# A change to a kernel

A Trainium2 kernel in raw Bass. Each change is traced through the code before it is run; then its result is given, and at the end why.

## The inputs

From the reference program:

~~~python
D_MODEL = 1024
BATCH = 1
SEQ = 1024
DEPTH = 1
DEC_BATCH = 8
DEC_SEQ = 8
PAST_LEN = 4096
PAGE_SIZE = 128
MIX_W = D_MODEL
POOL_W = MIX_W // 2
POOL_WINDOWS = (2, 4, 8, 16)
N_POOL_GROUPS = len(POOL_WINDOWS)
POOL_GROUP_W = POOL_W // N_POOL_GROUPS
POOL_HIST = max(POOL_WINDOWS) - 1
N_HEADS = 8
V_DIM = (MIX_W - POOL_W) // N_HEADS
NOPE_DIM = 64
ROPE_DIM = 32
Q_LORA = D_MODEL // 4
KV_LORA = D_MODEL // 4
IN_W = POOL_W + Q_LORA + KV_LORA + ROPE_DIM
D_FF = 4 * D_MODEL
N_MOD = 6
ROPE_BASE = 10000.0
EPS = 1e-6
Q_BLOCK = 128
SOFTMAX_SCALE = 1.0 / math.sqrt(NOPE_DIM + ROPE_DIM)
NEG_INF = -1e30
kernel_name = "hymba_pool_mla_adaln_decode_step"
_drawn_inputs = setup_inputs
def setup_inputs(seed: int = 0) -> dict:
    key = jax.random.key(seed)
    ks = jax.random.split(key, 32)
    f32 = jnp.float32
    n_pages = PAST_LEN // PAGE_SIZE
    n_used = DEC_BATCH * n_pages
    n_phys = n_used + n_used // 4
    nrm = lambda k, shape, s: jax.random.normal(k, shape, f32) * s
    page_table = jax.random.permutation(ks[0], n_phys)[:n_used].reshape(DEC_BATCH, n_pages).astype(jnp.int32)
    return {
        "x_prompt": nrm(ks[1], (BATCH, SEQ, D_MODEL), 1.0),
        "x_sample": nrm(ks[2], (DEC_BATCH, DEC_SEQ, D_MODEL), 1.0),
        "cache_latent": nrm(ks[3], (DEPTH, n_phys, PAGE_SIZE, KV_LORA), 1.0),
        "cache_krope": nrm(ks[4], (DEPTH, n_phys, PAGE_SIZE, ROPE_DIM), 1.0),
        "state_pool": nrm(ks[5], (DEPTH, DEC_BATCH, POOL_HIST, POOL_W), 1.0),
        "page_table": page_table,
        "c_prompt": nrm(ks[6], (BATCH, D_MODEL), 1.0),
        "c_sample": nrm(ks[7], (DEC_BATCH, D_MODEL), 1.0),
        "w_mod": nrm(ks[8], (DEPTH, D_MODEL, N_MOD * D_MODEL), 0.5 * D_MODEL ** -0.5),
        "b_mod": nrm(ks[9], (DEPTH, N_MOD * D_MODEL), 0.02),
        "g_mix": 1.0 + nrm(ks[10], (DEPTH, D_MODEL), 0.05),
        "w_in": nrm(ks[11], (DEPTH, D_MODEL, IN_W), D_MODEL ** -0.5),
        "g_q": 1.0 + nrm(ks[12], (DEPTH, Q_LORA), 0.05),
        "w_uq": nrm(ks[13], (DEPTH, Q_LORA, N_HEADS, NOPE_DIM + ROPE_DIM), Q_LORA ** -0.5),
        "g_kv": 1.0 + nrm(ks[14], (DEPTH, KV_LORA), 0.05),
        "w_uk": nrm(ks[15], (DEPTH, KV_LORA, N_HEADS, NOPE_DIM), KV_LORA ** -0.5),
        "w_uv": nrm(ks[16], (DEPTH, KV_LORA, N_HEADS, V_DIM), KV_LORA ** -0.5),
        "w_pool": nrm(ks[17], (DEPTH, N_POOL_GROUPS, POOL_GROUP_W, POOL_GROUP_W), POOL_GROUP_W ** -0.5),
        "pool_scale": 1.0 + nrm(ks[18], (DEPTH, POOL_W), 0.1),
        "w_out": nrm(ks[19], (DEPTH, MIX_W, D_MODEL), MIX_W ** -0.5),
        "g_mlp": 1.0 + nrm(ks[20], (DEPTH, D_MODEL), 0.05),
        "w_up": nrm(ks[21], (DEPTH, D_MODEL, D_FF), D_MODEL ** -0.5),
        "w_down": nrm(ks[22], (DEPTH, D_FF, D_MODEL), D_FF ** -0.5),
        "g_final": 1.0 + nrm(ks[23], (D_MODEL,), 0.05),
    }
def setup_inputs(seed=0):
    import zlib
    import numpy as np
    out = dict(_drawn_inputs(seed))
    spreads = {}
    factors = {'cache_latent': 8.0,
     'cache_krope': 8.0,
     'g_q': 8.0,
     'w_uk': 2.96,
     'pool_scale': 3.03,
     'g_mlp': 2.741}
    for name, (base, spread) in spreads.items():
        noise = np.random.default_rng([zlib.crc32(name.encode()), seed]).standard_normal(out[name].shape)
        drawn = base * np.exp(spread * noise) if base else spread * noise
        out[name] = __import__('jax').numpy.asarray(drawn.astype(out[name].dtype))
    for name, factor in factors.items():
        out[name] = (out[name] * factor).astype(out[name].dtype)
    return out
~~~

## The kernel

This version passes the check below. Parts that the changes do not touch are left out, as marked.

~~~python
from contextlib import ExitStack
import concourse.bass as bass
from concourse import mybir
F32 = mybir.dt.float32
F32R = mybir.dt.float32r
I32 = mybir.dt.int32
U32 = mybir.dt.uint32
ALU = mybir.AluOpType
ACT = mybir.ActivationFunctionType
AX_X = mybir.AxisListType.X
P = 128
D = 1024
KD = D // P
TP = 1024
PT = TP // P
NB, NS = 8, 8
TS = NB * NS
T = TP + TS
TT = PT + 1
H = 8
DN, DR, DV = 64, 32, 64
DQ = DN + DR
C = 256
CC = C // P
# ... lines 25 to 27 left out
HIST = 15
PADL = 16
FF = 4096
FG = 4
PAGES = 32
WT = C + C + DR
EPS = 1e-6
NEG = -1e30
SCALE = 1.0 / (DN + DR) ** 0.5
# ... lines 37 to 39 left out
V_MIX, V_MLP, V_FIN, V_POOL = 48, 56, 64, 72
K_ID, K_MASK, K_NEW, K_COS, K_SIN, K_CNT, K_OFF, K_ALL = 0, 128, 256, 320, 608, 896, 960, 965
PT_BANKS = (0, 1, 3)
# ... lines 43 to 50 stand in the diff
WO_UNITS = 3 * KD
UP_UNITS, DOWN_UNITS = 3 * FG, 3 * KD
GROUPS = FF // (FG * P)
# ... lines 54 to 73 left out
        self.eng, self.sem, self.n = eng, sem, 0
# ... lines 75 to 78 left out
def build(nc, x_p, x_s, cache_lat, cache_kr, state, table, c_p, c_s, w_mod, b_mod, g_mix, w_in, g_q, w_uq,
# ... lines 80 to 84 left out
    def sem(name):
        if name not in sems:
            sems[name] = ctx.enter_context(nc.semaphore(name))
        return sems[name]
# ... lines 89 to 93 left out
    SM = 16512
    X0 = SM + 7936
    H0 = X0 + KD * T * 4
    R0 = H0 + 2 * KD * T * 4
    END = 229368
    def at(name, shape, dt, offset):
        n = 4
        for s in shape[1:]:
            n *= s
        assert offset + n <= END, (name, offset + n - END)
        return nc.alloc_sbuf_tensor_at(name, list(shape), dt, offset=offset)
# ... lines 105 to 113 left out
    ident = sm("ident", [P, P])
# ... lines 115 to 126 left out
    idx = sm("idx", [P, NB, 5], U32)
# ... lines 128 to 138 left out
    krn = at("krn", [P, TS], F32, gate_at + 1472)
    ident2 = at("ident2", [P, 64], F32, gate_at + 1792)
# ... lines 141 to 202 left out
    prob = at("prob", [P, 2, TP], F32, X0)
    vhl = at("vhl", [P, 2, PT, 2 * DV], F32R, X0 + 8192)
    wmod2 = at("wmod2", [P, KD, 512], F32, X0 + 16384)
    wuk_raw = at("wuk_raw", [P, CC, DN], F32, R0 + 98304)
    wuk_hi = at("wuk_hi", [P, CC, DN], F32R, R0 + 98816)
    wuk_lo = at("wuk_lo", [P, CC, DN], F32R, R0 + 99328)
    mx = at("mx", [P, 2], F32, X0 + 34304)
    nmx = at("nmx", [P, 2], F32, X0 + 34336)
    den = at("den", [P, 2], F32, X0 + 34368)
    rden = at("rden", [P, 2], F32, X0 + 34400)
    qs = at("qs", [TS, H * DQ], F32, R0 + 73728)
# ... lines 214 to 241 stand in the diff
    wo_mid = at("wo_mid", [P, 4, 2, KD * P], F32R, R0 + 32768)
    wr = at("wr", [P, 3, 2, KD * P], F32R, R0 + 67584)
    wraw = at("wraw", [P, 2, KD * P], F32, R0 + 92160)
# ... lines 245 to 253 left out
    def bank(i):
        return psa[:, 512 * i:512 * i + 512]
# ... lines 256 to 270 left out
    def norm_act(act, x_ready, between):
# ... lines 272 to 276 left out
        for b, (c0, N) in blocks():
# ... lines 278 to 285 left out
        for b, (c0, N) in blocks():
            n = PL if b == 2 else N
            for c in range(KD):
                act.wait_ge(sem("n_t"), 8 * b + c + 1)
                act.activation(hhi[:, c, c0:c0 + n], sqb[:, b % 2, c, :n], ACT.Identity,
                               bias=modT[:, M_SH1 + c, 0:1]).then_inc(sem("n_hi"), 1)
# ... lines 292 to 294 left out
        for b, (c0, N) in blocks():
# ... lines 296 to 306 left out
        for b, (c0, N) in blocks():
# ... lines 308 to 312 left out
        for b, (c0, N) in blocks():
# ... lines 314 to 316 left out
        for b, (c0, N) in blocks():
# ... lines 318 to 333 left out
    def mod_matmuls(pe, w, out, chunks=range(KD)):
        for c in chunks:
            rows = slice(32 * (c % 2), 32 * (c % 2) + 9)
# ... lines 337 to 345 left out
    def _(sp):
# ... lines 347 to 364 left out
                sp.wait_ge(sem("split"), j - 1)
# ... lines 366 to 415 left out
        for b in range(NB):
            sp.dma_start(pool_s[b, HIST - NS:HIST, :], hist_s[b * NS:b * NS + NS, :]).then_inc(sem("stored"), 16)
# ... lines 418 to 434 left out
        sp.dma_start(qs[:, :], q_scr[PT, 0:TS, :]).then_inc(sem("s4_in"), 16)
# ... lines 436 to 454 left out
        load_wo(1)
        for b in range(NB):
# ... lines 457 to 463 stand in the diff
            load_wo(n)
        for i in range(GROUPS):
# ... lines 466 to 479 left out
    def _(g):
        chain = Chain(g, sem("pool_chain"))
        def split(hi, lo, src):
            chain(g.tensor_scalar(hi, src, 1.0, 0.0, ALU.mult, ALU.add))
            return g.tensor_tensor(lo, src, hi.bitcast(F32), ALU.subtract)
# ... lines 485 to 489 left out
        def split_raw(j):
# ... lines 491 to 502 left out
            split(hi, lo, src).then_inc(sem("split"), 1)
# ... lines 504 to 510 left out
        split(wq_hi[:, :, :], wq_lo[:, :, :], wq_raw[:, :, :]).then_inc(sem("wq_split"), 1)
# ... lines 512 to 514 left out
        g.wait_ge(sem("split"), 10)
# ... lines 516 to 530 left out
        g.tensor_tensor(pc_s[:, :, HIST:], pc_s[:, :, HIST:], src_s[:, :, HIST:], ALU.subtract).then_inc(sem("split"), 1)
        g.sem_inc(sem("wuk_split"), 1)
        def split_wuk(hh):
# ... lines 534 to 536 left out
            split(wuk_hi[:, :, :], wuk_lo[:, :, :], wuk_raw[:, :, :]).then_inc(sem("wuk_split"), 1)
        def split_v(hh, slot, q):
# ... lines 539 to 543 left out
            g.tensor_tensor(lo, src, hi.bitcast(F32), ALU.subtract).then_inc(sem("v_split"), 1)
# ... lines 545 to 548 left out
        def heads(i, last):
            for u in range(2):
                hh = 2 * i + u
                more = not (last and u)
                for t in range(PT):
                    n = (t + 1) * P
                    g.wait_ge(sem("rden"), 8 * hh + t + 1)
                    g.tensor_scalar(prob[:, t % 2, :n], prob[:, t % 2, :n], rden[:, t % 2:t % 2 + 1], 1.0,
                                    ALU.mult, ALU.mult).then_inc(sem("p_ready"), 1)
# ... lines 558 to 566 left out
        barrier(g, 3)
        lat_rows = cache_lat.rearrange("n (q r) c -> (n q) (r c)", r=8)
# ... lines 569 to 596 stand in the diff
            split(hi, lo, raw_in(n)).then_inc(sem("w_split"), 1)
        def split_up(i, f):
            if FG * i + f == 0:
                g.wait_ge(sem("at_mm"), 1)
            elif FG * i + f < 3:
# ... lines 602 to 605 left out
            split(hi, lo, raw_in(up_job(i, f))).then_inc(sem("w_split"), 1)
        def split_down(i, c):
            g.wait_ge(sem("unit_mm"), wo_unit_at(2, KD - 1) + 1 if i == 0 else down_unit_at(i - 1, 2, KD - 1) + 1)
            split(wd_hi[:, c, :], wd_lo[:, c, :], raw_in(down_job(i, c))).then_inc(sem("w_split"), 1)
# ... lines 610 to 633 stand in the diff
            for f in range(FG):
                split_up(i, f)
# ... lines 636 to 638 left out
    def _(pe):
        pe.wait_ge(sem("cst_ready"), 1)
        pe.wait_ge(sem("vec_in"), 16 * 5)
        pe.transpose(bank(6)[:, 0:NV], vrow[:, :], ident[0:NV, 0:NV])
# ... lines 643 to 692 left out
                    pe.wait_ge(sem("split"), c // 2 + 1)
# ... lines 694 to 698 left out
        U_BANKS = ((4, 5, 6), (7, 0, 1))
        for m in range(NG):
            pe.wait_ge(sem("split"), 5 + m)
# ... lines 702 to 753 left out
                pe.wait_ge(sem("split"), 10)
# ... lines 755 to 764 left out
        pe.wait_ge(sem("split"), 9)
# ... lines 766 to 800 left out
        def scores(hh, t):
            pe.wait_ge(sem("exp"), 8 * hh + t + 1)
            n = (t + 1) * P
            at0 = 2048 + 1024 * (t % 2)
# ... lines 805 to 880 left out
        for h in range(H):
            mm = pe.transpose(bank(4)[0:DQ, h * TS:h * TS + TS], qs[:, h * DQ:h * DQ + DQ], ident[0:TS, 0:TS])
        mm.then_inc(sem("qsT_mm"), 1)
        pe.transpose(bank(7)[0:64, 0:NS], mask_new[:, :], ident[0:NS, 0:NS]).then_inc(sem("mask_mm"), 1)
        pe.wait_ge(sem("wukT_ev"), 4)
        pe.wait_ge(sem("qsT_ev"), 1)
        for c in range(CC):
            for h in range(H):
                mm = pe.matmul(bank(5 + c)[:, h * TS:h * TS + TS], wukT[:, h, c * P:c * P + P],
                               qsT[0:DN, h * TS:h * TS + TS], start=True, stop=True)
# ... lines 891 to 983 stand in the diff
            return bank(u % BANKS)
        def wo_unit(p, n):
            u = wo_unit_at(p, n)
# ... lines 987 to 993 stand in the diff
                pe.wait_ge(sem("w_split"), n + 1)
            wh, wl = wo(n)
# ... lines 996 to 1041 left out
        def turn_half(p, j, half, out):
            t = TILES_OF[p][j]
            n = tile_rows(t)
            pe.wait_ge(sem("x_scaled"), KD * p + 4 * half + 4)
# ... lines 1046 to 1061 stand in the diff
        pe.wait_ge(sem("wuv_in"), 16)
        pe.wait_ge(sem("oT_ev"), NB)
        for h in range(H):
            rows = slice((h % 2) * DV, (h % 2) * DV + DV)
            at0 = 4 * TS + h // 2 * TS
            for c in range(CC):
                mm = pe.matmul(bank(7)[rows, at0:at0 + TS], wuv_all[:, c, h * DV:h * DV + DV],
                               oT[:, c, h, :, :].rearrange("p b s -> p (b s)"), start=(c == 0), stop=(c == CC - 1))
# ... lines 1070 to 1077 left out
        for i in range(GROUPS):
# ... lines 1079 to 1082 left out
            for p in range(3):
                for n in range(KD):
# ... lines 1085 to 1089 left out
                    if last and p >= 1 and n >= 2:
                        j, half = (n - 2) // 2, n % 2
# ... lines 1092 to 1106 left out
    def _(act):
        chain = Chain(act, sem("act_chain"))
        act.wait_ge(sem("c_copied"), 1)
        act.activation(cE[:, :, :], cT[:, :, :], ACT.Exp, scale=-1.0).then_inc(sem("c_exp"), 1)
# ... lines 1111 to 1137 left out
        for t in range(TT):
            n = tile_rows(t)
            act.wait_ge(sem("tok_mm"), t + 1)
            for half in range(2):
                chain(act.activation(junk[:n, :], bank(2 * (t % 2) + half)[:n, 0:C], ACT.Square,
                                     accum_out=ssq[:n, t, half:half + 1]))
            act.activation(rsq[:n, t, :], ssq[:n, t, :], ACT.Sqrt, bias=eps[:n, :], scale=1.0 / C)\
               .then_inc(sem("tok_root"), 1)
        U_BANKS = ((4, 5, 6), (7, 0, 1))
        for m in range(NG):
            act.wait_ge(sem("u_mm"), 3 * (m + 1))
            for b, (c0, N) in blocks():
                n = PL if b == 2 else N
                ev = act.activation(ue_p[:, m, PADL + c0:PADL + c0 + n], bank(U_BANKS[m % 2][b])[:, 0:n], ACT.Copy)
# ... lines 1152 to 1154 left out
            ev = act.activation(ue_s[:, m, :, HIST:],
# ... lines 1156 to 1168 left out
                act.wait_ge(sem("split"), 11)
# ... lines 1170 to 1193 left out
        act.wait_ge(sem("split"), 10)
        act.activation(hist_p[:, :], bank(4)[0:HIST, :], ACT.Copy).then_inc(sem("hist_new"), 1)
        pool_in_hi(3)
        for g in range(NG):
# ... lines 1198 to 1202 left out
            for b, (c0, N) in blocks():
                act.activation(cat[:, g, c0:c0 + N], bank(U_BANKS[g % 2][b])[:, 0:N], ACT.Copy,
                               scale=vecT[:, V_POOL + g:V_POOL + g + 1]).then_inc(sem("pool_ev"), 1)
# ... lines 1206 to 1228 left out
        def out_lo(hh, w):
            act.wait_ge(sem("pv_mm"), 2 * hh + w + 5)
            act.wait_ge(sem("o_sum"), 2 * hh + w + 1)
            act.activation(o_lo[:, w, :], bank(2 + w)[DV:P, :], ACT.Copy).then_inc(sem("o_lo_done"), 1)
        def exponentials(hh, t):
            n = (t + 1) * P
            act.wait_ge(sem("neg"), 8 * hh + t + 1)
            act.activation(prob[:, t % 2, 0:n], psa[:, 2048 + 1024 * (t % 2):2048 + 1024 * (t % 2) + n],
                           ACT.Exp, bias=nmx[:, t % 2:t % 2 + 1], scale=SCALE,
                           accum_out=den[:, t % 2:t % 2 + 1]).then_inc(sem("exp"), 1)
        def heads(i, last):
            for u in range(2):
                hh = 2 * i + u
                group = 0
                for t in range(PT):
# ... lines 1244 to 1247 left out
                    if t == 4:
                        act.wait_ge(sem("mod_mm"), hh + 5)
                        act.activation(modrow[0:9, 0, :], bank(2)[0:9, :], ACT.Copy)
                        act.activation(modrow[32:41, 0, :], bank(2)[32:41, :], ACT.Copy).then_inc(sem("mod_row"), 1)
# ... lines 1252 to 1269 left out
        for k in range(4):
            act.wait_ge(sem("wukT_mm"), k + 1)
# ... lines 1272 to 1337 stand in the diff
                act.activation(hhi[:, c, c0:c0 + N], cat[:, c, c0:c0 + N], ACT.Copy).then_inc(sem("cat_hi"), 1)
        cat_high(0)
# ... lines 1340 to 1344 left out
        chain(act.activation(cat[:, 4:8, TP:T], bank(7)[:, 4 * TS:8 * TS].rearrange("p (k n) -> p k n", k=4), ACT.Copy))
# ... lines 1346 to 1351 left out
        def root(p):
# ... lines 1353 to 1356 left out
            act.activation(rr1[:, :N], bank(7)[:, :N], ACT.Sqrt, bias=eps[:, :], scale=1.0 / D).then_inc(sem("n_root"), 1)
        def norm_high(p):
            c0, N = BLOCKS[ORDER[p]]
            base = 25 + (0, 8, 17)[p]
            if ORDER[p] == 2:
                act.wait_ge(sem("n_t"), base + 1)
                act.activation(hhi[:, :, TP:T], cat[:, :, TP:T], ACT.Copy).then_inc(sem("n_hi"), 1)
# ... lines 1364 to 1419 left out
    def _(v):
        chain = Chain(v, sem("dve_chain"))
        tt = v.tensor_tensor
# ... lines 1423 to 1442 left out
        def modulate(n0, src):
            rows = slice(n0, n0 + 4)
# ... lines 1445 to 1545 left out
        v.wait_ge(sem("split"), 10)
# ... lines 1547 to 1568 left out
        def turned_lo(hh, t, group):
            for j0 in range(0, t + 1, 4):
# ... lines 1571 to 1573 left out
                tt(ptb_lo[:, j0:j0 + nb, cols],
                   bank(PT_BANKS[group % 3])[:, 0:nb * P].rearrange("p (k n) -> p k n", k=nb),
                   ptb_hi[:, j0:j0 + nb, cols].bitcast(F32), ALU.subtract).then_inc(sem("pt_lo"), 1)
                group += 1
            return group
        def one_over_sum(hh, t):
            v.wait_ge(sem("exp"), 8 * hh + t + 3)
            v.reciprocal(rden[:, t % 2:t % 2 + 1], den[:, t % 2:t % 2 + 1]).then_inc(sem("rden"), 1)
# ... lines 1582 to 1585 left out
        def maximum(hh, t):
# ... lines 1587 to 1590 left out
            v.tensor_scalar(nmx[:, s], mx[:, s], -SCALE, 0.0, ALU.mult, ALU.add).then_inc(sem("neg"), 1)
        def heads(i, last):
            for u in range(2):
# ... lines 1594 to 1614 left out
                tt(modT[:, bass.ds(16 + 4 * hh, 4), 0:9], bank(2)[:, 0:36].rearrange("p (m n) -> p m n", m=4),
                   vecT[:, bass.ds(16 + 4 * hh, 4)].unsqueeze(2).to_broadcast([P, 4, 9]), ALU.add)\
# ... lines 1617 to 1623 left out
            heads(i, False)
        heads(H // 2 - 1, True)
# ... lines 1626 to 1683 stand in the diff
                v.wait_ge(sem("oT_mm"), b)
            v.tensor_scalar(o_b[:, :], bank(6)[:, 0:C], srd[:, :], 1.0, ALU.mult, ALU.mult).then_inc(sem("o_b"), 1)
        def keep_out(b):
            v.wait_ge(sem("oT_mm"), b + 1)
            for c in range(CC):
# ... lines 1689 to 1707 stand in the diff
            v.wait_ge(sem("cat_hi"), KD * p + c + 1)
            tt(hlo[:, c, c0:c0 + N], cat[:, c, c0:c0 + N], hhi[:, c, c0:c0 + N].bitcast(F32), ALU.subtract)\
                .then_inc(sem("cat_lo"), 1)
        def residual(u, p, n, m):
# ... lines 1712 to 1716 left out
            elif u >= BANKS:
                v.wait_ge(sem("unit_ev"), u - BANKS + 1)
            if ORDER[p] == 2:
                new = xT[:, n, TP:T].rearrange("p (b s) -> p b s", b=NB)
# ... lines 1721 to 1724 left out
            v.scalar_tensor_tensor(out=xT[:, n, c0:c0 + N], in0=out[:, 0:N], scalar=modT[:, n + m, 0:1],
                                   in1=xT[:, n, c0:c0 + N], op0=ALU.mult, op1=ALU.add).then_inc(sem("unit_ev"), 1)
        def add_squares(p):
# ... lines 1728 to 1732 left out
            tt(s[:, 0, :], s[:, 0, :], s[:, 1, :], ALU.add).then_inc(sem("n_sum"), 1)
        def norm_low(p):
# ... lines 1735 to 1738 left out
            if ORDER[p] == 2:
                sample_scale(v, chain, cat[:, :, TP:T], xT[:, :, TP:T], rr1[:, PL:PL + TS], A2, M_SH2).then_inc(sem("n_t"), 1)
                N, base = PL, base + 1
            def scale_x(c):
                v.scalar_tensor_tensor(out=cat[:, c, c0:c0 + N], in0=xT[:, c, c0:c0 + N], scalar=A2[:, c, 0:1],
                                       in1=rr1[:, :N], op0=ALU.mult, op1=ALU.mult).then_inc(sem("n_t"), 1)
            scale_x(0)
            if ORDER[p] == 2:
                v.wait_ge(sem("n_hi"), base)
                tt(hlo[:, :, TP:T], cat[:, :, TP:T], hhi[:, :, TP:T].bitcast(F32), ALU.subtract)
            for c in range(KD):
                if c + 1 < KD:
                    scale_x(c + 1)
                v.wait_ge(sem("n_hi"), base + c + 1)
                v.scalar_tensor_tensor(out=hlo[:, c, c0:c0 + N], in0=cat[:, c, c0:c0 + N], scalar=modT[:, M_SH2 + c, 0:1],
                                       in1=hhi[:, c, c0:c0 + N].bitcast(F32), op0=ALU.add, op1=ALU.subtract)\
                 .then_inc(sem("h_ready"), 1)
        normalise5(NB - 2)
        sums5(NB - 1)
        for c in range(KD):
            cat_low(0, c)
        keep_out(NB - 2)
        normalise5(NB - 1)
        keep_out(NB - 1)
        scaled(A2, M_SC2, V_MLP)
        for c in range(KD):
            cat_low(1, c)
# ... lines 1766 to 1776 left out
        def relu_low(i, k, f, p):
# ... lines 1778 to 1781 left out
            tt(out, out, g_relu[:, f, c0:c0 + N], ALU.mult).then_inc(sem("g_sq"), 1)
            v.wait_ge(sem("g_sq"), UP_UNITS * i + k + 1)
            v.wait_ge(sem("g_hi"), UP_UNITS * i + k + 1)
            tt(g_lo[:, f, c0:c0 + N], out, g_hi[:, f, c0:c0 + N].bitcast(F32), ALU.subtract).then_inc(sem("unit_ev"), 1)
# ... lines 1786 to 1790 left out
        def tile_inverse(p):
            v.wait_ge(sem("n_root"), 6 + p + 1)
            if p == 1:
                v.reciprocal(rr2[:, 6:10], rr2[:, 6:10])
                v.reciprocal(rr2[0:TS, 10:12], rr2[0:TS, 10:12]).then_inc(sem("n_inv"), 1)
            else:
                v.reciprocal(rr2[:, 6 * p:6 * p + 6], rr2[:, 6 * p:6 * p + 6]).then_inc(sem("n_inv"), 1)
# ... lines 1798 to 1874 left out
~~~

## The check

Each version is built for the chip and then run in the instruction-level simulator with its race detector on. The run must end, and the outputs must be finite and agree with the reference within bounds. A version can fail by a data race, a semaphore race, a deadlock, NaN or inf, wrong values, a read of memory that it has not written, or a refusal by the build. The simulator fills memory that was never written with NaN and refuses most reads of bytes that still belong to an earlier tile.

## Change 1, to the kernel above

~~~diff
--- before.py
+++ after.py
@@ -43,8 +43,8 @@
 KEYS = PAGES * P
 BLK = 512
 TILES = BLK // P
-NBLK = KEYS // BLK
-EXP_COLS = ((0, 1024), (1024, 2048), (2048, 3072), (3072, KEYS + NS))
+NPAIR = KEYS // (2 * BLK)
+HALF = KEYS // 2
 M_SH1, M_SC1, M_G1, M_SH2, M_SC2, M_G2 = (KD * j for j in range(6))
 ORDER = (0, 2, 1)
 BANKS = 7
@@ -214,28 +214,23 @@
     wuk_all = at("wuk_all", [P, CC, H * DN], F32, R0 + 76800)
     wukT = at("wukT", [DN, H, C], F32, R0 + 80896)
     qsT = at("qsT", [DQ, H * TS], F32, R0 + 89088)
-    q_hl = at("q_hl", [P, CC, NB, 2 * 64], F32R, X0)
-    qr_hl = at("qr_hl", [P, NB, 2 * 64], F32R, X0 + 8192)
-    s_sb = at("s_sb", [P, KEYS + NS], F32, X0 + 12288)
-    oT = at("oT", [P, CC, H, NB, NS], F32, X0 + 28704)
-    latn = at("latn", [P, CC, TS], F32, X0 + 32800)
-    o_b = at("o_b", [P, C], F32, X0 + 33312)
-    mx5 = at("mx5", [P, NBLK + 1], F32, X0 + 34336)
-    nmx5 = at("nmx5", [P, 1], F32, X0 + 34400)
-    den5 = at("den5", [P, len(EXP_COLS)], F32, X0 + 34432)
-    stat5 = at("stat5", [P, 2], F32, X0 + 34464)
-    sum5, srd = stat5[0:64, 0:1], stat5[:, 1:2]
-    kt_hi = at("kt_hi", [P, 2, CC, BLK], F32R, H0)
-    kt_lo = at("kt_lo", [P, 2, CC, BLK], F32R, H0 + 8192)
-    kr_t = at("kr_t", [P, 2, BLK], F32R, H0 + 16384)
-    s_lo = at("s_lo", [64, 2, BLK], F32, H0 + 16384)
-    pT = at("pT", [P, 2, 8 * 64], F32, R0 + 71680)
-    kr_hl = at("kr_hl", [P, PAGES, 2 * DR], F32R, H0 + 24576)
+    q_f = at("q_f", [P, CC, NB, 64], F32, X0)
+    qr4 = at("qr4", [P, TILES, NB, 64], F32, X0 + 4096)
+    s_sb = at("s_sb", [P, 2, HALF + NS], F32, X0 + 12288)
+    oT = at("oT", [P, CC, H, NB, NS], F32, X0 + 28736)
+    latn = at("latn", [P, CC, TS], F32, X0 + 32832)
+    o_b = at("o_b", [P, C], F32, X0 + 33344)
+    mx5 = at("mx5", [P, 2 * NPAIR + 1], F32, X0 + 34368)
+    den5 = at("den5", [P, 2 * NPAIR + 1], F32, X0 + 34432)
+    stat5 = at("stat5", [P, 4], F32, X0 + 34496)
+    max5, nmx5, sum5, srd = (stat5[:, k:k + 1] for k in range(4))
     pTn = at("pTn", [NS, 64], F32, X0 + 34528)
-    sn_lo = at("sn_lo", [64, NS], F32, X0 + 34784)
-    mask_q = at("mask_q", [P, NS], F32, X0 + 34496)
+    mask_q = at("mask_q", [64, NS], F32, X0 + 34784)
+    kt = at("kt", [P, 2, 2, CC, BLK], F32, H0)
+    kr_t = at("kr_t", [P, 2, 2, P], F32, H0 + 16384)
+    pT = at("pT", [P, 2, TILES, 2, 64], F32, R0 + 71680)
     page = at("page", [P, 2, PAGES, C], F32, R0)
-    pkr = at("pkr", [P, PAGES, DR], F32, R0 + 65536)
+    pkr = (at("pkr0", [P, PAGES, DR], F32, R0 + 65536), at("pkr1", [P, PAGES, DR], F32, H0 + 18432))
     lat_new = at("lat_new", [NS, 2, C], F32, R0 + 69632)
     wuv_all = at("wuv_all", [P, CC, H * DV], F32, R0 + 65536)
     wo_low = at("wo_low", [P, 2, 2, KD * P], F32R, R0)
@@ -457,7 +452,7 @@
             if b >= 2:
                 sp.wait_ge(sem("pv_new"), b - 1)
             if b == NB - 1:
-                sp.wait_ge(sem("kr_split"), 4 * NB)
+                sp.wait_ge(sem("t_mm"), 5 * (NPAIR * (NB - 1) - 1) + 3)
                 sp.dma_start(wuv_all[:, :, :], w_uv.rearrange("(k p) n -> p k n", p=P)).then_inc(sem("wuv_in"), 16)
             sp.dma_start(lat_new[:, b % 2, :], lat_s[b * NS:b * NS + NS, :]).then_inc(sem(f"new_in{b % 2}"), 16)
         for n in range(2, KD):
@@ -569,28 +564,21 @@
         kr_rows = cache_kr.rearrange("n (q r) c -> (n q) (r c)", r=32)
         def gather(b, j):
             if b >= 2:
-                g.wait_ge(sem("pv5"), 8 * (b - 2) + 2 * j + 2)
-                g.wait_ge(sem("t_mm"), 3 * (NBLK * (b - 2) + 2 * j + 2))
+                g.wait_ge(sem("pv5"), NPAIR * (b - 2) + j + 1)
             u = b % 2
             g.indirect_dma_start(page[:, 1 - u, 8 * j:8 * j + 8, :].rearrange("p r c -> p (r c)"), None, lat_rows,
                                  bass.IndirectOffsetOnAxis(idx[:, b, j:j + 1], 0)).then_inc(sem(f"page_in{u}{j}"), 16)
         def gather_rope(b):
-            if b >= 1:
-                g.wait_ge(sem("kr_split"), 4 * b)
-            g.indirect_dma_start(pkr[:, :, :].rearrange("p r c -> p (r c)"), None, kr_rows,
-                                 bass.IndirectOffsetOnAxis(idx[:, b, 4:5], 0)).then_inc(sem("pkr_in"), 16)
-        def split_rope(b, j):
-            g.wait_ge(sem("pkr_in"), 16 * (b + 1))
-            if b >= 1:
-                g.wait_ge(sem("t_mm"), 3 * (NBLK * (b - 1) + 2 * j + 2))
-            rows = slice(8 * j, 8 * j + 8)
-            split(kr_hl[:, rows, 0:DR], kr_hl[:, rows, DR:], pkr[:, rows, :]).then_inc(sem("kr_split"), 1)
+            if b >= 2:
+                g.wait_ge(sem("t_mm"), 5 * (NPAIR * (b - 1) - 1) + 3)
+            g.indirect_dma_start(pkr[b % 2][:, :, :].rearrange("p r c -> p (r c)"), None, kr_rows,
+                                 bass.IndirectOffsetOnAxis(idx[:, b, 4:5], 0)).then_inc(sem(f"pkr_in{b % 2}"), 16)
         def raw_in(q):
             g.wait_ge(sem(f"w_in{q % 2}"), 16 * (q // 2 + 1))
             return wraw[:, q % 2, :]
         def split_wo(n):
             if n >= 2:
-                g.wait_ge(sem("pv5"), 8 * (NB - 1))
+                g.wait_ge(sem("pv5"), NPAIR * (NB - 1))
             if n >= 6:
                 g.wait_ge(sem("pv_new"), NB)
             hi, lo = wo(n)
@@ -610,24 +598,16 @@
         gather_rope(0)
         for j in range(4):
             gather(0, j)
+        gather_rope(1)
         barrier(g, 4)
         for j in range(4):
-            split_rope(0, j)
-        gather_rope(1)
-        for j in range(3):
             gather(1, j)
         split_wo(0)
         split_wo(1)
-        for b in range(NB):
+        for b in range(2, NB):
+            gather_rope(b)
             for j in range(4):
-                if j == 0 and 1 <= b:
-                    gather(b, 3)
-                elif j >= 1 and 1 <= b < NB - 1:
-                    gather(b + 1, j - 1)
-                if b + 1 < NB:
-                    split_rope(b + 1, j)
-            if b + 2 < NB:
-                gather_rope(b + 2)
+                gather(b, j)
         for n in range(2, KD):
             split_wo(n)
         for i in range(GROUPS):
@@ -891,93 +871,110 @@
             mm.then_inc(sem("ql_mm"), 1)
         barrier(pe, 4)
         def turn_keys(n):
-            b, k = n // NBLK, n % NBLK
-            u = b % 2
-            if k % 2 == 0:
-                pe.wait_ge(sem(f"page_in{u}{k // 2}"), 16 * (b // 2 + 1))
+            b, k = n // NPAIR, n % NPAIR
+            pe.wait_ge(sem(f"page_in{b % 2}{k}"), 16 * (b // 2 + 1))
+            def keys(i):
+                G = 4 * n + i
+                if G >= 3:
+                    before = G - 3
+                    if before % 2:
+                        pe.wait_ge(sem("kt_v"), 3 * (before // 4) + before % 4)
+                    else:
+                        pe.wait_ge(sem("kt_a"), before // 2 + 1)
+                for j in range(TILES):
+                    mm = pe.transpose(bank(G % 3)[:, j * P:j * P + P],
+                                      page[:, 1 - b % 2, 8 * k + 4 * (i // 2) + j, i % 2 * P:i % 2 * P + P], ident[:, :])
+                mm.then_inc(sem("t_mm"), 1)
+            keys(0)
+            keys(1)
+            if k == 0:
+                pe.wait_ge(sem(f"pkr_in{b % 2}"), 16 * (b // 2 + 1))
+            if n >= 1:
+                pe.wait_ge(sem("kt_v"), 3 * n - 1)
+            for h in range(2):
+                t0 = 8 * k + 4 * h
+                mm = pe.transpose(bank(3)[:, h * P:h * P + P], pkr[b % 2][:, t0:t0 + TILES, :].rearrange("p t r -> p (t r)"),
+                                  ident[:, :])
+            mm.then_inc(sem("t_mm"), 1)
+            keys(2)
+            keys(3)
+        def key_scores(n):
+            b, u = n // NPAIR, n % 2
+            pe.wait_ge(sem("kt_a"), 2 * n + 2)
+            pe.wait_ge(sem("kt_v"), 3 * n + 3)
+            if n >= 1:
+                pe.wait_ge(sem("s_ev"), n)
             for c in range(CC):
-                if n >= 1:
-                    pe.wait_ge(sem("t_lo"), 2 * (n - 1) + c + 1)
-                for j in range(TILES):
-                    mm = pe.transpose(bank(c)[:, j * P:j * P + P], page[:, 1 - u, TILES * k + j, c * P:c * P + P], ident[:, :])
-                mm.then_inc(sem("t_mm"), 1)
-            pe.wait_ge(sem("kr_split"), 4 * b + k // 2 + 1)
-            if n >= 1:
-                pe.wait_ge(sem("kr_ev"), n)
+                for h in range(2):
+                    pe.matmul(bank(4)[64 * h:64 * h + 64, :], q_f[:, c, b, :], kt[:, u, h, c, :], start=(c == 0), stop=False)
             for j in range(TILES):
-                mm = pe.transpose(bank(2)[0:2 * DR, j * P:j * P + P], kr_hl[:, TILES * k + j, :].bitcast(F32), ident[:, :])
-            mm.then_inc(sem("t_mm"), 1)
-        def key_scores(n):
-            b, u = n // NBLK, n % 2
-            pe.wait_ge(sem("t_lo"), 2 * n + 2)
-            pe.wait_ge(sem("kr_ev"), n + 1)
-            if n >= 2:
-                pe.wait_ge(sem("s_add"), n - 1)
-            out = bank(3 + u)
-            pe.matmul(out, q_hl[:, 0, b, :], kt_hi[:, u, 0, :], start=True, stop=False)
-            for c in range(CC):
-                pe.matmul(out[0:64, :], q_hl[:, c, b, 0:64], kt_lo[:, u, c, :], start=False, stop=False)
-            pe.matmul(out, q_hl[:, 1, b, :], kt_hi[:, u, 1, :], start=False, stop=False)
-            mm = pe.matmul(out, qr_hl[64:128, b, :], kr_t[64:128, u, :], start=False, stop=True)
+                for h in range(2):
+                    mm = pe.matmul(bank(4)[64 * h:64 * h + 64, j * P:j * P + P], qr4[:, j, b, :], kr_t[:, u, h, :],
+                                   start=False, stop=(j == TILES - 1))
             mm.then_inc(sem("s5_mm"), 1)
         def new_scores(b):
             if b >= 2:
-                pe.wait_ge(sem("oT_ev"), b - 1)
-            if b >= 1:
-                pe.wait_ge(sem("pn_ev"), b)
+                pe.wait_ge(sem("pn_ev"), b - 1)
             new = slice(b * NS, b * NS + NS)
             for c in range(CC):
-                pe.matmul(bank(7)[:, 0:NS], q_hl[:, c, b, :].bitcast(F32), latn[:, c, new], start=(c == 0), stop=False)
-            pe.matmul(bank(7)[:, 0:NS], qr_hl[64:96, b, :].bitcast(F32), krn[64:96, new], start=False, stop=True)\
+                pe.matmul(bank(7)[0:64, 0:NS], q_f[:, c, b, :], latn[:, c, new], start=(c == 0), stop=False)
+            pe.matmul(bank(7)[0:64, 0:NS], qr4[64:96, 2, b, :], krn[64:96, new], start=False, stop=True)\
               .then_inc(sem("sn_mm"), 1)
         def turn_probs(b, j):
-            half = slice(64 * (b % 2), 64 * (b % 2) + 64)
-            pe.wait_ge(sem("exp5"), 4 * b + j + 1)
-            if 4 * b + j >= 1:
-                pe.wait_ge(sem("p5_ev"), 4 * b + j)
-            for t in range(8):
-                mm = pe.transpose(bank(5)[:, 64 * t:64 * t + 64], s_sb[half, (8 * j + t) * P:(8 * j + t) * P + P], ident[half, half])
+            pe.wait_ge(sem("exp5"), 5 * b + j + 1)
+            if NPAIR * b + j >= 1:
+                pe.wait_ge(sem("p5_ev"), NPAIR * b + j)
+            for t in range(TILES):
+                at0 = BLK * j + P * t
+                mm = pe.transpose(bank(5)[:, P * t:P * t + P], s_sb[:, b % 2, at0:at0 + P], ident[:, :])
             mm.then_inc(sem("p5_mm"), 1)
-            if j == 3:
-                pe.wait_ge(sem("s_max"), b + 1)
-                pe.transpose(bank(7)[0:NS, 64:128], s_sb[half, KEYS:], ident[half, half]).then_inc(sem("pn_mm"), 1)
-        def times_latents(b, i):
-            if i == 0 and b >= 1:
+            if j == NPAIR - 1:
+                pe.wait_ge(sem("exp5"), 5 * b + 5)
+                pe.wait_ge(sem("sn_ev"), min(b + 2, NB))
+                if b >= 1:
+                    pe.wait_ge(sem("oT_ev"), b)
+                pe.transpose(bank(7)[0:NS, 64:128], s_sb[0:64, b % 2, HALF:], ident[0:64, 0:64]).then_inc(sem("pn_mm"), 1)
+        def times_latents(b, j):
+            if j == 0 and b >= 1:
                 pe.wait_ge(sem("o_b"), b)
-            if i % 2 == 0:
-                pe.wait_ge(sem("p5_ev"), 4 * b + i // 2 + 1)
-            for t in range(4 * i, 4 * i + 4):
-                rows = slice(64 * (t % 2), 64 * (t % 2) + 64)
-                mm = pe.matmul(bank(6)[rows, 0:C], pT[:, i // 2 % 2, 64 * (t % 8):64 * (t % 8) + 64],
-                               page[:, 1 - b % 2, t, :], start=(t < 2), stop=(t == PAGES - 1))
+            pe.wait_ge(sem("p5_ev"), NPAIR * b + j + 1)
+            for t in range(TILES):
+                for h in range(2):
+                    mm = pe.matmul(bank(6)[64 * h:64 * h + 64, 0:C], pT[:, j % 2, t, h, :], page[:, 1 - b % 2, 8 * j + 4 * h + t, :],
+                                   start=(j == 0 and t == 0), stop=(h == 1 and j == NPAIR - 1 and t == TILES - 1))
             mm.then_inc(sem("pv5"), 1)
-            if i == 7:
+            if j == NPAIR - 1:
                 pe.wait_ge(sem("pn_ev"), b + 1)
                 pe.wait_ge(sem(f"new_in{b % 2}"), 16 * (b // 2 + 1))
                 pe.matmul(bank(6)[0:64, 0:C], pTn[:, :], lat_new[:, b % 2, :], start=False, stop=True).then_inc(sem("pv_new"), 1)
         def turn_out(b):
             pe.wait_ge(sem("o_b"), b + 1)
-            pe.wait_ge(sem("pn_ev"), min(b + 2, NB))
+            pe.wait_ge(sem("sn_ev"), min(b + 3, NB))
+            if b == NB - 1:
+                pe.wait_ge(sem("pn_ev"), NB)
+                pe.wait_ge(sem("oT_ev"), NB - 1)
+            elif b >= 1:
+                pe.wait_ge(sem("pn_ev"), b + 1)
             for c in range(CC):
                 mm = pe.matmul(bank(7)[:, P + 64 * c:P + 64 * c + 64], o_b[:, c * P:c * P + P], ident2[:, :],
                                start=True, stop=True)
             mm.then_inc(sem("oT_mm"), 1)
         turn_keys(0)
-        for n in range(NBLK * NB):
-            b, k = n // NBLK, n % NBLK
-            if n + 1 < NBLK * NB:
+        for n in range(NPAIR * NB):
+            b, k = n // NPAIR, n % NPAIR
+            if n + 1 < NPAIR * NB:
                 turn_keys(n + 1)
+            if b >= 1:
+                turn_probs(b - 1, k)
+            if b >= 2 and k == 2:
+                turn_out(b - 2)
             key_scores(n)
-            if b >= 1 and 1 <= k <= 4:
-                turn_probs(b - 1, k - 1)
-            if b >= 2 and k < 2:
-                times_latents(b - 2, 6 + k)
-            if b >= 1 and k >= 2:
-                times_latents(b - 1, k - 2)
-            if b >= 2 and k == 5:
-                turn_out(b - 2)
-            if k == NBLK - 1:
+            if k == 0:
                 new_scores(b)
+                if b >= 2:
+                    times_latents(b - 2, NPAIR - 1)
+            elif b >= 1:
+                times_latents(b - 1, k - 1)
         def unit_bank(u):
             if u >= BANKS:
                 pe.wait_ge(sem("unit_ev"), u - BANKS + 1)
@@ -987,7 +984,9 @@
             c0, N = BLOCKS[ORDER[p]]
             out = unit_bank(u)
             if u == 3:
-                pe.wait_ge(sem("s_add"), NBLK * NB)
+                pe.wait_ge(sem("kt_v"), 3 * NPAIR * NB)
+            if u == 4:
+                pe.wait_ge(sem("s_ev"), NPAIR * NB)
             if u == 6:
                 pe.wait_ge(sem("o_b"), NB)
             if p == 0:
@@ -1046,16 +1045,14 @@
             for c in range(4):
                 mm = pe.transpose(out[:n, c * P:c * P + P], cat[:, 4 * half + c, t * P:t * P + n], ident[:, :])
             mm.then_inc(sem("tile_turned"), 1)
-        times_latents(NB - 2, 6)
-        times_latents(NB - 2, 7)
+        times_latents(NB - 2, NPAIR - 1)
         turn_probs(NB - 1, 0)
-        for j in range(4):
-            if j < 3:
+        for j in range(NPAIR):
+            if j == 2:
+                turn_out(NB - 2)
+            if j < NPAIR - 1:
                 turn_probs(NB - 1, j + 1)
-            times_latents(NB - 1, 2 * j)
-            if j == 3:
-                turn_out(NB - 2)
-            times_latents(NB - 1, 2 * j + 1)
+            times_latents(NB - 1, j)
         wo_unit(0, 0)
         turn_out(NB - 1)
         wo_unit(0, 1)
@@ -1272,66 +1269,58 @@
             act.activation(wukT[:, 2 * k:2 * k + 2, :], bank(k)[0:DN, :].rearrange("p (h c) -> p h c", h=2), ACT.Copy)\
                .then_inc(sem("wukT_ev"), 1)
         act.wait_ge(sem("qsT_ev"), 1)
-        for r0 in (64, 96):
-            ev = act.activation(qr_hl[r0:r0 + DR, :, 0:64].rearrange("p b (h s) -> p b h s", h=H),
-                                qsT[DN:DQ, :].rearrange("p (h b s) -> p b h s", h=H, b=NB), ACT.Copy)
-        ev.then_inc(sem("qr_hi"), 1)
-        for c in range(CC):
-            act.wait_ge(sem("ql_mm"), c + 1)
-            act.activation(q_hl[:, c, :, 0:64].rearrange("p b (h s) -> p b h s", h=H),
-                           bank(5 + c).rearrange("p (h b s) -> p b h s", h=H, b=NB), ACT.Copy).then_inc(sem("ql_hi"), 1)
+        act.wait_ge(sem("qr_clear"), 1)
+        for j in (0, 1):
+            act.activation(qr4[32 * j:32 * j + DR, j, :, :].rearrange("p b (h s) -> p b h s", h=H),
+                           qsT[DN:DQ, :].rearrange("p (h b s) -> p b h s", h=H, b=NB), ACT.Copy)
+        act.wait_ge(sem("ql_mm"), 1)
+        act.activation(q_f[:, 0, :, :].rearrange("p b (h s) -> p b h s", h=H),
+                       bank(5).rearrange("p (h b s) -> p b h s", h=H, b=NB), ACT.Copy)
         barrier(act, 4)
-        def turned_hi5(n):
-            for c in range(CC):
-                act.wait_ge(sem("t_mm"), 3 * n + c + 1)
-                if n >= 2:
-                    act.wait_ge(sem("s5_mm"), n - 1)
-                act.activation(kt_hi[:, n % 2, c, :], bank(c), ACT.Copy).then_inc(sem("t_hi"), 1)
-        def scores_lo(n):
-            act.wait_ge(sem("s5_mm"), n + 1)
+        def keys_turned(n, h):
+            act.wait_ge(sem("t_mm"), 5 * n + 3 * h + 1)
             if n >= 2:
-                act.wait_ge(sem("s_add"), n - 1)
-            act.activation(s_lo[:, n % 2, :], bank(3 + n % 2)[64:128, :], ACT.Copy).then_inc(sem("s5_lo"), 1)
+                act.wait_ge(sem("s5_mm"), n - 1)
+            act.activation(kt[:, n % 2, h, 0, :], bank((4 * n + 2 * h) % 3), ACT.Copy).then_inc(sem("kt_a"), 1)
         def exponentials5(b, j):
-            half = slice(64 * (b % 2), 64 * (b % 2) + 64)
-            c0, c1 = EXP_COLS[j]
             act.wait_ge(sem("s_max"), b + 1)
             if j == 0 and b >= 1:
                 act.wait_ge(sem("sums5"), b)
-            act.activation(s_sb[half, c0:c1], s_sb[half, c0:c1], ACT.Exp, bias=nmx5[half, :],
-                           accum_out=den5[half, j:j + 1]).then_inc(sem("exp5"), 1)
+            rows, c0, c1 = (slice(0, P), BLK * j, BLK * j + BLK) if j < NPAIR else (slice(0, 64), HALF, HALF + NS)
+            act.activation(s_sb[rows, b % 2, c0:c1], s_sb[rows, b % 2, c0:c1], ACT.Exp, bias=nmx5[rows, :], scale=SCALE,
+                           accum_out=den5[rows, j:j + 1]).then_inc(sem("exp5"), 1)
         def probs_turned(b, j):
-            act.wait_ge(sem("p5_mm"), 4 * b + j + 1)
-            if 4 * b + j >= 2:
-                act.wait_ge(sem("pv5"), 2 * (4 * b + j - 2) + 2)
-            act.activation(pT[:, j % 2, :], bank(5), ACT.Copy).then_inc(sem("p5_ev"), 1)
-            if j == 3:
+            g = NPAIR * b + j
+            act.wait_ge(sem("p5_mm"), g + 1)
+            if g >= 2:
+                act.wait_ge(sem("pv5"), g - 1)
+            act.activation(pT[:, j % 2, :, :, :].rearrange("p t h q -> p (t h q)"), bank(5), ACT.Copy).then_inc(sem("p5_ev"), 1)
+            if j == NPAIR - 1:
                 act.wait_ge(sem("pn_mm"), b + 1)
                 if b >= 1:
                     act.wait_ge(sem("pv_new"), b)
                 act.activation(pTn[:, :], bank(7)[0:NS, 64:128], ACT.Copy).then_inc(sem("pn_ev"), 1)
-        def new_lo(b):
-            act.wait_ge(sem("sn_mm"), b + 1)
+        keys_turned(0, 0)
+        keys_turned(0, 1)
+        for n in range(NPAIR * NB):
+            b, k = n // NPAIR, n % NPAIR
+            if n + 1 < NPAIR * NB:
+                keys_turned(n + 1, 0)
             if b >= 1:
-                act.wait_ge(sem("s_max"), b)
-            act.activation(sn_lo[:, :], bank(7)[64:128, 0:NS], ACT.Copy).then_inc(sem("sn_lo_done"), 1)
-        turned_hi5(0)
-        for n in range(NBLK * NB):
-            b, k = n // NBLK, n % NBLK
-            if n + 1 < NBLK * NB:
-                turned_hi5(n + 1)
-            scores_lo(n)
-            if b >= 1 and k < 4:
                 exponentials5(b - 1, k)
-            if b >= 1 and 1 <= k <= 4:
-                probs_turned(b - 1, k - 1)
-            if k == NBLK - 1:
-                new_lo(b)
-        for j in range(4):
+                if k == NPAIR - 1:
+                    exponentials5(b - 1, NPAIR)
+            if n + 1 < NPAIR * NB:
+                keys_turned(n + 1, 1)
+            if b >= 1:
+                probs_turned(b - 1, k)
+        for j in range(NPAIR):
             exponentials5(NB - 1, j)
+            if j == NPAIR - 1:
+                exponentials5(NB - 1, NPAIR)
             if j >= 1:
                 probs_turned(NB - 1, j - 1)
-        probs_turned(NB - 1, 3)
+        probs_turned(NB - 1, NPAIR - 1)
         def cat_high(p):
             c0, N = BLOCKS[ORDER[p]]
             for c in range(KD):
@@ -1626,58 +1615,64 @@
         barrier(v, 3)
         v.wait_ge(sem("qsT_mm"), 1)
         v.tensor_copy(qsT[:, :], bank(4)[0:DQ, :]).then_inc(sem("qsT_ev"), 1)
+        v.memset(qr4[:, :, :, :], 0.0).then_inc(sem("qr_clear"), 1)
         tt(latn[:, :, :], latT_hi[:, :, TP:T].bitcast(F32), latT_lo[:, :, TP:T].bitcast(F32), ALU.add)
-        v.memset(qr_hl[96:128, :, 64:128].bitcast(F32), 0.0)
+        tt(ident2[:, :], ident[:, 0:64], ident[:, 64:128], ALU.add)
         v.wait_ge(sem("mask_mm"), 1)
-        tt(ident2[:, :], ident[:, 0:64], ident[:, 64:128], ALU.add)
-        for r0 in (0, 64):
-            v.tensor_copy(mask_q[r0:r0 + 64, :], bank(7)[0:64, 0:NS])
-        v.wait_ge(sem("qr_hi"), 1)
-        tt(qr_hl[64:96, :, 64:128].rearrange("p b (h s) -> p b h s", h=H),
-           qsT[DN:DQ, :].rearrange("p (h b s) -> p b h s", h=H, b=NB),
-           qr_hl[64:96, :, 0:64].bitcast(F32).rearrange("p b (h s) -> p b h s", h=H), ALU.subtract)
-        for c in range(CC):
-            v.wait_ge(sem("ql_hi"), c + 1)
-            tt(q_hl[:, c, :, 64:128].rearrange("p b (h s) -> p b h s", h=H),
-               bank(5 + c).rearrange("p (h b s) -> p b h s", h=H, b=NB),
-               q_hl[:, c, :, 0:64].bitcast(F32).rearrange("p b (h s) -> p b h s", h=H), ALU.subtract)
+        v.tensor_copy(mask_q[:, :], bank(7)[0:64, 0:NS])
+        v.wait_ge(sem("qsT_ev"), 1)
+        v.wait_ge(sem("qr_clear"), 1)
+        for j in (2, 3):
+            v.tensor_copy(qr4[32 * j:32 * j + DR, j, :, :].rearrange("p b (h s) -> p b h s", h=H),
+                          qsT[DN:DQ, :].rearrange("p (h b s) -> p b h s", h=H, b=NB))
+        v.wait_ge(sem("ql_mm"), 2)
+        v.tensor_copy(q_f[:, 1, :, :].rearrange("p b (h s) -> p b h s", h=H),
+                      bank(6).rearrange("p (h b s) -> p b h s", h=H, b=NB))
         barrier(v, 4)
-        def turned_lo5(n):
-            for c in range(CC):
-                v.wait_ge(sem("t_hi"), 2 * n + c + 1)
-                tt(kt_lo[:, n % 2, c, :], bank(c), kt_hi[:, n % 2, c, :].bitcast(F32), ALU.subtract).then_inc(sem("t_lo"), 1)
-            v.wait_ge(sem("t_mm"), 3 * n + 3)
+        def keys_turned(n):
+            def keys(h):
+                v.wait_ge(sem("t_mm"), 5 * n + 3 * h + 2)
+                v.tensor_copy(kt[:, n % 2, h, 1, :], bank((4 * n + 2 * h + 1) % 3)).then_inc(sem("kt_v"), 1)
             if n >= 2:
                 v.wait_ge(sem("s5_mm"), n - 1)
-            v.tensor_copy(kr_t[64:128, n % 2, :], bank(2)[0:2 * DR, :]).then_inc(sem("kr_ev"), 1)
-        def scores_add(n):
-            b, k = n // NBLK, n % NBLK
-            half = slice(64 * (b % 2), 64 * (b % 2) + 64)
-            v.wait_ge(sem("s5_lo"), n + 1)
-            if b >= 2 and k == 0:
+            keys(0)
+            v.wait_ge(sem("t_mm"), 5 * n + 3)
+            v.tensor_copy(kr_t[:, n % 2, :, :].rearrange("p h k -> p (h k)"), bank(3)[:, 0:2 * P]).then_inc(sem("kt_v"), 1)
+            keys(1)
+        def scores_out(n):
+            b, k = n // NPAIR, n % NPAIR
+            v.wait_ge(sem("s5_mm"), n + 1)
+            if b >= 2:
+                v.wait_ge(sem("p5_mm"), NPAIR * (b - 2) + k + 1)
+            if b >= 1 and k == 0:
+                v.wait_ge(sem("s_max"), b)
+            v.tensor_scalar(s_sb[:, b % 2, BLK * k:BLK * k + BLK], bank(4), 1.0, None, ALU.mult, ALU.max,
+                            accum_out=mx5[:, k:k + 1]).then_inc(sem("s_ev"), 1)
+        def new_out(b):
+            new = s_sb[0:64, b % 2, HALF:]
+            v.wait_ge(sem("sn_mm"), b + 1)
+            if b >= 2:
                 v.wait_ge(sem("pn_mm"), b - 1)
-            v.tensor_tensor_reduce(s_sb[half, BLK * k:BLK * k + BLK], bank(3 + n % 2)[0:64, :], s_lo[:, n % 2, :],
-                                   SCALE, NEG, ALU.add, ALU.max, mx5[half, k:k + 1]).then_inc(sem("s_add"), 1)
+            tt(new, bank(7)[0:64, 0:NS], mask_q[:, :], ALU.add).then_inc(sem("sn_ev"), 1)
+            v.wait_ge(sem("sn_ev"), b + 1)
+            chain(v.reduce_max(mx5[0:64, NPAIR:NPAIR + 1], new, axis=AX_X))
         def maximum5(b):
-            half = slice(64 * (b % 2), 64 * (b % 2) + 64)
-            new = s_sb[half, KEYS:]
-            v.wait_ge(sem("sn_lo_done"), b + 1)
-            chain(tt(new, bank(7)[0:64, 0:NS], sn_lo[:, :], ALU.add))
-            chain(v.scalar_tensor_tensor(out=new, in0=new, scalar=SCALE, in1=mask_q[half, :], op0=ALU.mult, op1=ALU.add))
-            v.wait_ge(sem("s_add"), NBLK * (b + 1))
-            chain(v.reduce_max(mx5[half, NBLK:], new, axis=AX_X))
+            v.wait_ge(sem("s_ev"), NPAIR * (b + 1))
+            chain(v.tensor_copy(mx5[0:64, NPAIR + 1:], mx5[64:128, 0:NPAIR]))
+            chain(v.reduce_max(max5[0:64, :], mx5[0:64, :], axis=AX_X))
             if b >= 1:
-                v.wait_ge(sem("exp5"), 4 * b)
-            v.reduce_max(nmx5[half, :], mx5[half, :], axis=AX_X, negate=True).then_inc(sem("s_max"), 1)
+                v.wait_ge(sem("exp5"), 5 * b)
+            v.tensor_scalar(nmx5[0:64, :], max5[0:64, :], -SCALE, 0.0, ALU.mult, ALU.add)
+            v.tensor_scalar(nmx5[64:128, :], max5[0:64, :], -SCALE, 0.0, ALU.mult, ALU.add).then_inc(sem("s_max"), 1)
         def sums5(b):
-            half = slice(64 * (b % 2), 64 * (b % 2) + 64)
-            v.wait_ge(sem("exp5"), 4 * b + 4)
-            v.reduce_sum(sum5[:, :], den5[half, :], axis=AX_X).then_inc(sem("sums5"), 1)
+            v.wait_ge(sem("exp5"), 5 * b + 5)
+            chain(v.tensor_copy(den5[0:64, NPAIR + 1:], den5[64:128, 0:NPAIR]))
+            v.reduce_sum(sum5[0:64, :], den5[0:64, :], axis=AX_X).then_inc(sem("sums5"), 1)
             v.wait_ge(sem("sums5"), b + 1)
             if b >= 1:
                 v.wait_ge(sem("o_b"), b)
             for r0 in (0, 64):
-                chain(v.reciprocal(srd[r0:r0 + 64, :], sum5[:, :]))
+                chain(v.reciprocal(srd[r0:r0 + 64, :], sum5[0:64, :]))
         def normalise5(b):
             v.wait_ge(sem("pv_new"), b + 1)
             if b >= 1:
@@ -1689,19 +1684,21 @@
                 ev = v.tensor_copy(oT[:, c, :, b:b + 1, :],
                                    bank(7)[:, P + 64 * c:P + 64 * c + 64].rearrange("p (h o s) -> p h o s", h=H, o=1))
             ev.then_inc(sem("oT_ev"), 1)
-        turned_lo5(0)
-        for n in range(NBLK * NB):
-            b, k = n // NBLK, n % NBLK
-            if n + 1 < NBLK * NB:
-                turned_lo5(n + 1)
-            scores_add(n)
+        keys_turned(0)
+        for n in range(NPAIR * NB):
+            b, k = n // NPAIR, n % NPAIR
+            if n + 1 < NPAIR * NB:
+                keys_turned(n + 1)
             if b >= 2 and k == 2:
-                normalise5(b - 2)
-            if b >= 2 and k == 6:
                 keep_out(b - 2)
-            if b >= 1 and k == 4:
+            if b >= 1 and k == NPAIR - 1:
                 sums5(b - 1)
-            if k == NBLK - 1:
+            scores_out(n)
+            if k == 0:
+                new_out(b)
+                if b >= 2:
+                    normalise5(b - 2)
+            if k == NPAIR - 1:
                 maximum5(b)
         def cat_low(p, c):
             c0, N = BLOCKS[ORDER[p]]
~~~

### Trace

1. The hunks, in order.
- Constants: `NBLK`, `EXP_COLS` become `NPAIR` = 4096/1024 = 4 and `HALF` = 2048.
- Buffers: `q_f`, `qr4`, `s_sb` [P,2,2056], `mx5`, `den5` (9 columns), `stat5`, `mask_q`, `kt`, `kr_t`, `pT`, and a second `pkr` at H0+18432.
- SP: the `wuv_all` load waits on `t_mm`.
- Pool queue: rope splitting goes; `gather` and `gather_rope` get new waits; `gather_rope(1)` moves before `barrier(g, 4)`.
- PE: `turn_keys`, `key_scores`, `new_scores`, `turn_probs`, `times_latents`, `turn_out` and the main loop are rewritten; banks 0-2 rotate for keys, 3 rope, 4 scores, 5 probabilities, 6 output, 7 shared.
- `wo_unit`: units 3 and 4 wait on `kt_v` and `s_ev`.
- PE tail: `turn_out(NB - 2)` goes to j == 2, before the last `turn_probs`.
- ScalarE: set-up, `keys_turned`, `exponentials5`, `probs_turned`, loop and tail.
- VectorE: set-up, `keys_turned`, `scores_out`, `new_out`, `maximum5`, `sums5`; the loop.

2. Space in X0, in bytes: `q_f` 0-4096, `qr4` to 12288, `s_sb` 16448 bytes to 28736, `oT` to 32832, `latn` to 33344, `o_b` to 34368, `mx5` 36 bytes to 34404, `den5` 34432-34468, `stat5` 34496-34512, `pTn` 34528-34784, `mask_q` to 34816. X0 is 8·1088·4 = 34816, so it is exactly full with no overlap. In H0, `kt` ends at 16384, `kr_t` at 18432, `pkr1` at 22528. `pT` is 4096 bytes, as before.

3. Does `gather_rope(1)`, issued before barrier 4, land on live bytes? The layout of H0 between barriers 3 and 4 stands in left-out lines. This stays open and is not charged.

4. Rope reuse: `gather_rope(2)` waits for `t_mm` 5·3+3 = 18, the rope transpose of n = 3, the last reader of `pkr[0]`. For b = 7 the wait is 5·23+3, n = 23, the last of b = 5. SP's wait 5·27+3 is the last rope read of b = 6. These agree.

5. Key banks. G = 4n+i uses bank G%3. PE order per n on `t_mm` is 5n+1, +2, rope +3, +4, +5. ScalarE waits 5n+1 and 5n+4; VectorE 5n+2, 5n+3, 5n+5. For n = 0, `keys(3)` has before = 0 and waits `kt_a` 1. For G = 4, before = 1 needs `kt_v` 1; G = 6, before = 3 needs `kt_v` 3, which is `keys(1)` of VectorE. Rope of n = 1 needs `kt_v` 2, the `kr_t` copy. All counts fit.

6. Are scores and values paired properly? `qr4[:, j]` is zero outside rows 32j..32j+31, and `kr_t` rows 32j..32j+31 hold tile j, so the K=128 product picks one tile. Row half h, column 512k+128j of `s_sb` is page tile 8k+4h+j. `turn_probs` gives columns (h, q) in each 128, and `times_latents` pairs them with page 8j+4h+t. The two `start=True` halves write quadrants 0-1 and 2-3; the Trainium skill's PSUM page makes the cleared region bank × written quadrants, so neither clears the other.

7. Softmax: `mx5[0:64, 5:9]` takes the upper half's four maxima, column 4 the new keys. `nmx5` is written for both halves before `s_max`. `den5` has the same form. The mask is added before scaling; the masked value stays hugely negative. Nothing is wrong here.

8. Steady loop, bank 7, at b = 3. `new_scores(3)` waits `pn_ev` 2; `new_out(3)` increments `sn_ev` to 4. At k = 2 `turn_out(1)` waits `o_b` 2, `sn_ev` 4, `pn_ev` 2. VectorE's `keep_out(1)` at k = 2 sets `oT_ev` 2. At k = 3 `turn_probs(2, 3)` waits `exp5` 15, `sn_ev` 4 and `oT_ev` 2. Each producer stands earlier or in an independent queue position: `keep_out(1)` precedes `scores_out` of (3,2), which depends only on `key_scores`. The loop runs, and the bank's accesses are ordered.

9. The tail. The last trips of the VectorE loop call `keep_out(b - 2)` for b = 2..7, so `oT_ev` ends at 6 after `keep_out(5)`. PE then issues `times_latents(6, 3)`, `turn_probs(7, 0)`, `turn_probs(7, 1)`, `times_latents(7, 0)`, `turn_probs(7, 2)`, `times_latents(7, 1)`, `turn_out(6)`, `turn_probs(7, 3)`.
Are the waits up to there met? `times_latents(7, 0)` wants `o_b` 7, from `normalise5(6)`, the first VectorE tail call, which wants `pv_new` 7. `turn_out(6)` wants `o_b` 7, `sn_ev` 8, `pn_ev` 7, all met. `oT_mm` becomes 7.

10. `turn_probs(7, 3)`: the transposes increment `p5_mm` to 32. Then, with b = 7:
`if b >= 1: pe.wait_ge(sem("oT_ev"), b)`
needs `oT_ev` 7, hence `keep_out(6)`. Where does VectorE issue it? The unchanged tail reads `normalise5(NB - 2)`, `sums5(NB - 1)`, `for c in range(KD): cat_low(0, c)`, and only then `keep_out(NB - 2)`. So does `cat_low(0, 0)` get through first? It executes `v.wait_ge(sem("cat_hi"), KD * p + c + 1)`, that is `cat_hi` 1.

11. `cat_hi` is incremented in ScalarE's `cat_high`, and `cat_high(0)` stands after `probs_turned(NB - 1, NPAIR - 1)`. That call, with j = 3, executes `act.wait_ge(sem("pn_mm"), b + 1)`, `pn_mm` 8. The eighth `pn_mm` is the transpose that PE holds behind `oT_ev` 7. The ring is PE (`oT_ev` 7) → VectorE (`cat_hi` 1, before `keep_out(6)`) → ScalarE (`pn_mm` 8, before `cat_high(0)`) → PE. Could another queue break it? The only printed `oT_ev` increment is in `keep_out`, the only printed `cat_hi` increment in `cat_high`, and each queue issues in program order. The removed `turn_probs` waited only on `s_max` before this transpose, so the edge is new.

12. Remaining places. `unit_bank` extra waits: `kt_v` 96 and `s_ev` 32 are the totals, correct. `split_wo` waits `pv5` 28, the end of b = 6, correct for n = 2..5. `turn_out(7)` is never reached.

13. Weighing: the H0 question of step 3 rests on unseen lines. The ring in steps 9 to 11 depends on no timing; with every other wait met, three engines stop in the stage-5 tail. The forecast is a deadlock there, before the out projection.

Verdict before the run: it deadlocks (chance of passing: 3 in 100).

### Result

The version deadlocked.

~~~text
DeadlockException: Deadlock detected!
simulate(): machine quiescent with 52 timeline(s) still parked — deadlock:
  core 0 I-1061: parked on SemWait { wait: SyncWait { sync_type: semaphore, id: 140, ant_name: Some("pv_new"), wait_mode: sem_ge_imm, wait_value: Some(8), wait_reg: None }, receive_overhead_ns: 8 }
  core 0 I-12985: parked on SemWait { wait: SyncWait { sync_type: semaphore, id: 211, ant_name: Some("pn_mm"), wait_mode: sem_ge_imm, wait_value: Some(8), wait_reg: None }, receive_overhead_ns: 4 }
  core 0 I-15242: parked on SemWait { wait: SyncWait { sync_type: semaphore, id: 238, ant_name: Some("cat_hi"), wait_mode: sem_ge_imm, wait_value: Some(1), wait_reg: None }, receive_overhead_ns: 7 }
  core 0 I-363: parked on SemWait { wait: SyncWait { sync_type: semaphore, id: 143, ant_name: Some("w_split"), wait_mode: sem_ge_imm, wait_value: Some(7), wait_reg: None }, receive_overhead_ns: 0 }
[cut]
~~~

## Trying a fix

Steps 9 to 11 found this fault. The message's `pn_mm` 8 is ScalarE in `probs_turned(7, 3)`, and `cat_hi` 1 is VectorE in `cat_low(0, 0)`. The cut part presumably holds PE's `oT_ev` 7; `pv_new` 8 and `w_split` 7 wait downstream.

~~~diff
--- before.py
+++ after.py
@@ -1753,7 +1753,7 @@
         normalise5(NB - 2)
         sums5(NB - 1)
+        keep_out(NB - 2)
         for c in range(KD):
             cat_low(0, c)
-        keep_out(NB - 2)
         normalise5(NB - 1)
         keep_out(NB - 1)
~~~

`keep_out(6)` now needs only `oT_mm` 7, from `turn_out(6)`, which PE issues before the held transpose. `sums5(7)` before it needs `exp5` 40 and `o_b` 7, neither behind that transpose. `oT_ev` 7 then frees PE, `pn_mm` 8 frees ScalarE, and `cat_hi` follows. No count or buffer changes, and the wait that guards bank 7 stays. The remaining risk is a hidden race or value fault, such as the early `gather_rope(1)` over unprinted H0 tenants. Chance of passing: 85 in 100.

The patched version passed the check.

The run confirms the ring and its cure: with `keep_out(6)` ahead of `cat_low(0, 0)` the program ends and the outputs agree. It was not run on a chip. The patch adds no wait and no new order before `cat_low(0, 0)`, since `cat_hi` 1 already depends on `oT_ev` 7 through `pn_mm` 8. That `oT_ev` 7 was parked was a guess at cut lines, borne out by the code. No other printed place needs mending.

## Why change 1 failed

The deciding rule comes from the code: a wait cannot be met by an increment queued behind something that depends on that wait. The same tail order stands in the earlier passing kernel. What protected it there was that the last transpose asked for no `oT_ev`, so `cat_hi` 1 to 8 never depended on `keep_out(6)`. A chip would hang too (not run), because each engine runs its own in-order stream and synchronizes only through semaphores.

The trace in hindsight. The trace's forecast was right, and steps 9 to 11 decided it.

Step 8, "depends only on `key_scores`", is false: `scores_out` at (3,2) also waits for `p5_mm` 4·(3−2)+2+1 = 7. That is `turn_probs(1, 2)`, issued earlier, so the loop still runs.

Step 11, "waited only on `s_max`", is false: the old call also waited on `exp5` and `p5_ev`; `s_max` was the extra wait at j == 3. None was `oT_ev`.

Step 12 puts the waits on `kt_v` 96 and `s_ev` 32 in `unit_bank`, which is false: they stand in `wo_unit`, as step 1 says. The totals are right.

Step 3 rested on left-out lines. The patched version keeps that early `gather_rope(1)` and passes, so the checker finds no fault there. The run showed no second fault.

To carry over. When a change adds a wait on a semaphore that another engine raises, check every wait queued before that increment, through any third engine, for dependence on the work now held. Do the last trip by hand, since the tail's order can differ from the loop's.
